# A change to a kernel

A Trainium2 kernel in raw Bass. Each change is traced through the code before it is run; then its result is given, and at the end why.

## The inputs

From the reference program:

~~~python
D_MODEL = 2048
BATCH = 1
SEQ = 256
DEPTH = 2
GRID_W = 64
CTX_LEN = 256
D_MLSTM = D_MODEL // 2
N_MLSTM_HEADS = 4
MLSTM_HEAD_DIM = D_MLSTM // N_MLSTM_HEADS
MLSTM_CHUNK = 64
QK_CONV = 3
N_DIR = 2
D_POOL = D_MODEL - D_MLSTM
POOL_WINDOWS = (2, 4, 8, 16)
N_POOL_GROUPS = len(POOL_WINDOWS)
POOL_GROUP_DIM = D_POOL // N_POOL_GROUPS
N_GATE = 2 * N_DIR * N_MLSTM_HEADS
N_IN_EVEN = 5 * D_MLSTM + N_GATE + 2 * D_POOL
EVEN_SPLITS = (D_MLSTM, 2 * D_MLSTM, 3 * D_MLSTM, 4 * D_MLSTM, 5 * D_MLSTM,
               5 * D_MLSTM + N_GATE, 5 * D_MLSTM + N_GATE + D_POOL)
D_SGU = D_MODEL
N_SGU_HEADS = 8
SGU_HEAD_DIM = D_SGU // N_SGU_HEADS
SGU_CHUNK = 128
N_IN_ODD = 3 * D_SGU
N_EVEN = (DEPTH + 1) // 2
N_ODD = DEPTH // 2
DEEPNORM_ALPHA = (2.0 * DEPTH) ** 0.25
DEEPNORM_BETA = (8.0 * DEPTH) ** -0.25
LN_EPS = 1e-5
DEPTH_2 = 1
PLE_DIM = 256
RMS_EPS = 1e-6
N_HEADS = 16
QK_NOPE_DIM = 128
QK_ROPE_DIM = 64
V_HEAD_DIM = 128
QK_HEAD_DIM = QK_NOPE_DIM + QK_ROPE_DIM
def setup_inputs(seed=0):
    out = dict(first_inputs(seed))
    for name, value in second_inputs(seed + 1).items():
        if name != "x":
            out[name + "_2"] = value
    return out
def setup_inputs(seed=0):
    import zlib
    import numpy as np
    out = dict(_drawn_inputs(seed))
    spreads = {}
    factors = {'ctx': 2.855,
     'conv_qk': 2.719,
     'b_igate': 64.0,
     'mh_norm_g': 5.963,
     'pool_scale': 4.221,
     'sgu_ln_g': 4.774,
     'sgu_ln_b': 7.933,
     'b_sp': 3.501,
     'b_gate_2': 8.0,
     'q_norm_2': 4.816,
     'kv_norm_2': 3.941,
     'b_rg_a_2': 64.0,
     'b_rg_x_2': 64.0,
     'ple_norm_2': 26.025,
     'conv_b_2': 5.63,
     'ffn_norm_2': 2.923}
    for name, (base, spread) in spreads.items():
        noise = np.random.default_rng([zlib.crc32(name.encode()), seed]).standard_normal(out[name].shape)
        drawn = base * np.exp(spread * noise) if base else spread * noise
        out[name] = __import__('jax').numpy.asarray(drawn.astype(out[name].dtype))
    for name, factor in factors.items():
        out[name] = (out[name] * factor).astype(out[name].dtype)
    return out
~~~

## The kernel

This version passes the check below. Parts that the changes do not touch are left out, as marked.

~~~python
from contextlib import ExitStack
import numpy as np
import concourse.bass as bass
from concourse import mybir
F32 = mybir.dt.float32
F32R = mybir.dt.float32r
U32 = mybir.dt.uint32
F16 = mybir.dt.float16
BF16 = mybir.dt.bfloat16
ALU = mybir.AluOpType
ACT = mybir.ActivationFunctionType
AX = mybir.AxisListType.X
# ... lines 13 to 32 left out
TG = 8
GR = 4
NG = KC // GR
BIG = 3.0e38
BARRED = -1.0e37
GATE_UP = 2.0 ** 15
# ... lines 39 to 95 left out
ADA = [("A", g, i, f) for g in range(NG) for i in range(8) for f in range(2)]
FIRST = (ADA[:30] + [("L", 0, 0, 0)] + ADA[30:37] + [("L", 0, 0, 1)] + ADA[37:45] + [("L", 1, 0, 0)]
         + ADA[45:52] + [("L", 1, 0, 1)] + ADA[52:] + [("L", g, 0, f) for g in (2, 3) for f in range(2)])
ROW_END = [[FIRST.index(("A", g, 4 * b + 3, 1)) for b in range(2)] for g in range(NG)]
# ... lines 100 to 142 left out
def program(nc, A, out):
    with ExitStack() as ctx:
# ... lines 145 to 158 left out
        mod = fixed("mod", [P, 96, 2], F32)
# ... lines 160 to 174 left out
        def S(name):
            if name not in sems:
                sems[name] = ctx.enter_context(nc.semaphore(name))
            return sems[name]
# ... lines 179 to 196 left out
        tc_ = zone("tmp_ctx", 66, [P, KC, T])
        tl_ = zone("tmp_lat", 82, [P, KC, T])
# ... lines 199 to 270 left out
        W = zone("peer_w", 32, [P, I2, T])
# ... lines 272 to 299 left out
        SPLITS = {
# ... lines 301 to 304 left out
            "pg": (xc, rt, "n2_hi", NG, "n2", 2)}
        block = ctx.enter_context(nc.Block())
        @block.sync
        def _(sp):
# ... lines 309 to 338 left out
            for g in range(NG):
                sp.wait_ge(S("final"), g + 1)
                sp.dma_start(out[:, g * GR:(g + 1) * GR, :], h[:, g * GR:(g + 1) * GR, :]).then_inc(S("out_done"), 16)
            sp.wait_ge(S("out_done"), 16 * NG)
# ... lines 343 to 355 left out
        def _(pool):
            def split_lo(name):
                if name in SPLITS:
                    pair, src, hi_name, before, done, n = SPLITS[name]
                    for g in range(n):
                        pool.wait_ge(S(hi_name), before + g + 1)
                        pool.tensor_tensor(flat(pair[1][:, g * GR:(g + 1) * GR, :]), flat(src[:, g * GR:(g + 1) * GR, :]),
# ... lines 363 to 395 left out
        def _(pe):
            def moving_ready(name, g):
# ... lines 398 to 401 left out
                else:
                    pe.wait_ge(S(done + "_dve"), sum(NG - e for e in earlier) + g - n + 1)
            def two_units(s, mv):
                for j, g in TURNS[s.name]:
# ... lines 406 to 420 left out
                    if j == 1 and g == NG - 1:
# ... lines 422 to 469 left out
            def v1_tokens():
                s = PLAN["v1"]
                pe.wait_ge(tile_free["D"], TILES + s.td)
                for j in range(s.npi):
                    n, block, g = s.n0 + j, j // NG, j % NG
# ... lines 475 to 495 left out
                    pe.wait_ge(tile_free["A"], TILES + s.ta)
# ... lines 497 to 517 left out
            def feature_sum(src, dst, ready, value, done):
                n = src.shape[1]
                for k in range(n):
                    if k % GR == 0 and (k == 0 or n == KC):
                        pe.wait_ge(S(ready), value + k // GR)
                    mm = pe.matmul(dst, ones, src[:, k, :], start=(k == 0), stop=(k == n - 1))
                mm.then_inc(S(done), 1)
            def ple_sums(a, b):
                pe.wait_ge(S("rms_t"), NG + b)
                for k in range(GR * a, GR * b):
                    if k % GR == 0:
                        pe.wait_ge(S("rms_in"), NG + 1 + k // GR)
                    mm = pe.matmul(bank[4][:, 0:T], ones, rq3[:, k, :], start=(k == 0), stop=(k == KC - 1),
                                   skip_group_check=True)
                if b == NG:
# ... lines 533 to 539 left out
            def ada_half(u, g, i, f):
                b = i // 4
                rows = bank[4 + b]
                if i % 4 == 0 and f == 0 and g:
                    pe.wait_ge(S("ada_rows"), 2 * (g - 1) + b + 1)
                for q in range(2):
                    k = 4 * (i % 4) + 2 * f + q
                    pe.matmul(rows[0:4, :], ch[:, k, :], hb[u][:, q * 512:(q + 1) * 512],
                              start=(k == 0), stop=False, skip_group_check=True)
                    mm = pe.matmul(rows[0:2, :], ch[:, k, 0:2], lb[u][:, q * 512:(q + 1) * 512],
                                   start=False, stop=(k == KC - 1), skip_group_check=True)
                mm.then_inc(half_done, 1)
            def ada_turn(g):
                pe.wait_ge(S("ada_rows"), 2 * g + 2)
                if g:
                    pe.wait_ge(S("mod_ready"), g)
# ... lines 556 to 571 left out
            for x, (kind, g, i, f) in enumerate(FIRST):
                u = x % NBUF
                for turned in range(NG - 1):
# ... lines 575 to 632 left out
            pe.wait_ge(S("mod_ready"), NG + 1)
# ... lines 634 to 641 left out
            pe.wait_ge(tile_free["A"], TILES + PLAN["poolw"].ta)
# ... lines 643 to 778 left out
            def att_transposes(hd):
# ... lines 780 to 782 left out
                for at_, src in ((P, 0), (T, P), (0, T)):
                    mm = pe.transpose(bank[2][:, at_:at_ + P], sm[hd % 2][:, src:src + P], ident)
# ... lines 785 to 838 left out
            pe.wait_ge(S("n1_ready"), NG)
# ... lines 840 to 863 left out
            pe.wait_ge(S("pu_ready"), NG)
# ... lines 865 to 869 left out
                pe.wait_ge(tile_free["A"], TILES + s.ta)
# ... lines 871 to 907 left out
                pe.wait_ge(tile_free["A"], TILES + s.ta - 1)
# ... lines 909 to 920 left out
                                    pe.wait_ge(tile_free["A"], TILES + s.ta)
# ... lines 922 to 932 left out
            pe.wait_ge(S("rms_t"), NG + 1)
            for j in range(2):
                for f in range(2):
                    b = (2 * (s.n0 + j) + f) % NBUF
                    pe.wait_ge(lo_done, 2 * (s.n0 + j) + f + 1)
                    if j == 0 and f == 1:
                        pe.wait_ge(S("rms_t"), NG + 2)
                    for t in range(4):
                        i = 8 * j + 4 * f + t
                        if j == 1 and i % 2 == 0:
                            pe.wait_ge(tile_free["A"], TILES + s.ta + i - 6)
                        for k in range(2):
                            for w, x in ((hb, 0), (hb, 1), (lb, 0)):
                                mm = pe.matmul(pp_tile(i),
                                               w[b][:, (2 * t + k) * P:(2 * t + k + 1) * P], pt_r[:, x, k, :],
                                               start=(k == 0 and w is hb and x == 0), stop=(k == 1 and w is lb),
                                               skip_group_check=True)
                    mm.then_inc(half_done, 1)
            pe.wait_ge(tile_free["A"], TILES + s.ta + 12)
            def pg_extra(it, j):
                if j == 0:
                    ple_sums(3, NG)
                    pe.wait_ge(tile_free["A"], TILES + PLAN["pg"].ta)
            run("pg", [xc], extra=pg_extra, early=True)
            acc_sum(bank[7][:, 0:T], 4, "rms_sum")
        @block.scalar
        def _(act):
            def hi(n, place, halves=(0, 1)):
                slot, loads, n_static = place
                act.wait_ge(slot_loaded[slot], 16 * loads)
                for f in halves:
                    b = (2 * n_static + f) % NBUF
                    act.wait_ge(half_done, 2 * n + f + 1)
                    act.activation(hb[b][:], ring[slot][:, f * HALF:(f + 1) * HALF], ACT.Copy).then_inc(hi_done, 1)
            def ahead(s, j, it, last):
                L = len(s.pattern)
                n = s.n0 + j + 1 + it * s.npi
                if j + 1 < s.npi:
                    u = s.u0 + s.npos[j + 1]
                    hi(n, (u % RING, u // RING + 1 + it * (L // RING), s.n0 + j + 1))
                elif not last:
                    u = s.u0 + s.npos[0]
                    hi(n, (u % RING, u // RING + 1 + (it + 1) * (L // RING), s.n0 + s.npi))
                else:
                    u = first_n_after(s)
                    if u is not None :
                        hi(n, (u % RING, u // RING + 1, s.n0 + s.npi * s.iters))
            def by_group(dst, src, func, ready, before, done):
                for g in range(NG):
                    act.wait_ge(S(ready), before + g + 1)
                    act.activation(flat(dst[:, g * GR:(g + 1) * GR, :]), flat(src[:, g * GR:(g + 1) * GR, :]), func
                                   ).then_inc(S(done), 1)
            roots = [0]
            def root(ap):
                roots[0] += 1
                act.preload_act_table(ACT.Sqrt)
                act.wait_ge(S("var_ready"), roots[0])
                act.activation(ap, ap, ACT.Sqrt).then_inc(S("root_done"), 1)
            def run(name, evac=None, first=(), mid=None, table=None, led=False):
                s = PLAN[name]
                def body(it, last):
                    for j in range(s.npi):
                        if j or not led:
                            ahead(s, j, it, last)
                        if j == 0 and table is not None and isinstance(it, int) and it == 0:
                            act.preload_act_table(table)
                        if evac is not None:
                            act.wait_ge(half_done, NBUF + 2 * (s.n0 + j + it * s.npi) + 2)
                            i = j + it * s.npi
                            evac(i, bank[(s.t0 + j) % TILES][:, 0:T]).then_inc(tile_free["A"], 1)
                        if first and isinstance(it, int) and it == 0 and j < len(first):
                            first[j]()
                iterations(act, s, body, mid, 1 if first or table is not None else 0)
            def at_chunk(t, i):
                if isinstance(i, int):
                    return t[:, i, :]
                return t[:, bass.ds(i, 1), :].rearrange("p a t -> p (a t)")
            act.wait_ge(S("cond_in"), 16)
            act.activation(flat(cond[:]), flat(cond[:]), ACT.Silu).then_inc(S("cond_ready"), 1)
            act.wait_ge(S("cond_ready"), 1)
            act.activation(ch[:, :, 0:2], cond[:], ACT.Copy).then_inc(S("cond_ready"), 1)
            act.wait_ge(S("init"), 1)
            s0 = PLAN["first"]
# ... lines 1016 to 1021 stand in the diff
                                   ).then_inc(S("xm_hi"), 1)
            for x in range(2 * NFIRST + 2):
                for g in range(NG):
                    for b in range(2):
                        if x == ROW_END[g][b] + 4:
                            act.wait_ge(half_done, NBUF + ROW_END[g][b] + 1)
                            ada_row(b)
                    if x == (ENDS[g] + 10 if g < 3 else 2 * NFIRST):
                        x_hi(g)
                u = s0.u0 + x // 2
                hi(x // 2, (u % RING, u // RING + 1, x // 2), (x % 2,))
# ... lines 1033 to 1042 stand in the diff
            run("v")
            act.wait_ge(S("gate_rows"), 2)
            act.activation(erow[:], erow[:], ACT.Exp, scale=-1.0).then_inc(S("rows_ready"), 1)
            def alpha_x():
                act.activation(flat(h[:]), flat(h[:]), ACT.Copy, scale=ALPHA).then_inc(S("ax0"), 1)
            run("k", first=(alpha_x,))
            run("q")
            act.wait_ge(tile_free["D"], TILES + PLAN["q"].td)
            act.activation(flat(kk[:]), flat(kk[:]), ACT.Silu).then_inc(S("qk_silu"), 1)
            act.wait_ge(tile_free["D"], TILES + PLAN["o"].td)
            act.activation(flat(qq[:]), flat(qq[:]), ACT.Silu).then_inc(S("qk_silu"), 1)
            act.preload_act_table(ACT.Sigmoid)
            s = PLAN["o"]
            for j in range(s.npi):
                ahead(s, j, 0, True)
                if j % 4 == 3:
                    act.wait_ge(half_done, NBUF + 2 * (s.n0 + j) + 2)
                    for t in range(2):
                        for q in range(2):
                            act.activation(sigo[:, t, j // 4 * 2 + q, :],
                                           bank[(s.t0 + 2 * (j // 4) + t) % TILES][:, q * T:(q + 1) * T], ACT.Sigmoid
                                           ).then_inc(tile_free["A"], 1)
            run("zm", lambda i, ps: act.activation(at_chunk(silm, i), ps, ACT.Silu), table=ACT.Silu)
            run("up")
            run("zp", lambda i, ps: act.activation(at_chunk(silp, i), ps, ACT.Silu), table=ACT.Silu)
            act.preload_act_table(ACT.Exp)
            act.wait_ge(S("pooled"), 1)
            for b in range(NH):
                act.wait_ge(S("bc_done"), b + 1)
                act.activation(flat(mb[:, 2 * b:2 * b + 2, :]), bank[4 + b][:], ACT.Copy).then_inc(S("bc_kept"), 1)
            act.wait_ge(S("bc_kept"), NH)
            act.wait_ge(S("scan_in"), 1)
            act.wait_ge(plain_done, PLAN["poolw"].p0 + 1)
            def weights(i):
                hd, d = i // 2, i % 2
                if i >= 2:
                    act.wait_ge(S("num_done"), i - 1)
                for t in range(4):
                    ins = act.activation(pt[i % 2][:, t, :], mb[:, i, :], ACT.Exp, scale=-1.0,
                                         bias=acol[:, d, t, hd:hd + 1])
                ins.then_inc(S("gexp"), 1)
            def forward_h(hd):
                act.wait_ge(S("den_f"), hd + 1)
                for c in range(2):
                    ins = act.activation(hk[:, hd, c, :], bank[c][:, 0:T], ACT.Copy, scale=dcol[:, 0, c:c + 1])
                ins.then_inc(S("h_half"), 1)
            def y_hi(g):
                act.wait_ge(S("y0"), g + 1)
                act.activation(flat(xl[0][:, g * GR:(g + 1) * GR, :]), flat(y0[:, g * GR:(g + 1) * GR, :]), ACT.Copy
                               ).then_inc(S("y0_hi"), 1)
            weights(0)
            weights(1)
            forward_h(0)
            y_hi(0)
            weights(2)
            weights(3)
            weights(4)
            forward_h(1)
            y_hi(1)
            weights(5)
            weights(6)
            forward_h(2)
            weights(7)
            root(hvar[:, 0:3, :])
            forward_h(3)
            root(hvar[:, 3:4, :])
            y_hi(2)
            y_hi(3)
            run("out0")
            act.dma_start(sgr[:], A["sgr"]).then_inc(S("sgr_in"), 16)
            ahead(PLAN["v1"], 0, 0, False)
            by_group(sq0, h, ACT.Square, "ln0_c", 0, "ln0_in")
            root(rstd[:])
            by_group(xl[0], tx, ACT.Copy, "xm1_tmp", 0, "xm1_hi")
            run("v1", led=True)
            run("u1", lambda i, ps: act.activation(at_chunk(uu, i), ps, ACT.Copy), first=(lambda: root(vrs[:]),))
            run("z1", lambda i, ps: act.activation(at_chunk(zz, i), ps, ACT.Silu), table=ACT.Silu)
            by_group(yh[0], uu, ACT.Copy, "y1", 0, "y1_hi")
            run("out1")
            ahead(PLAN["cc"], 0, 0, False)
# ... lines 1123 to 1146 left out
            act.activation(lam_s[:], lam_s[:], ACT.Exp, scale=-1.0).then_inc(S("lam_exp"), 1)
            def att_exp(hd):
                act.wait_ge(S("att_max"), hd + 1)
                for t, a, n in ((1, 0, T), (0, T, P)):
                    act.activation(sm[hd % 2][:, a:a + n], bank[(4, 7)[hd % 2]][:, a:a + n], ACT.Exp, scale=SCALE,
                                   bias=mx[:, 2 * (hd % 4) + t:2 * (hd % 4) + t + 1],
# ... lines 1153 to 1178 left out
            def rnn_sigmoids(c):
                act.wait_ge(S("rg_done"), c + 1)
                b = bank[5 + c % 2]
                act.activation(b[:, 0:T], b[:, 0:T], ACT.Sigmoid, bias=V("b_ra", c))
                act.activation(b[:, T:2 * T], b[:, T:2 * T], ACT.Sigmoid, bias=V("b_rx", c)).then_inc(S("rg_r"), 1)
# ... lines 1184 to 1203 left out
            for j in range(s.npi):
# ... lines 1205 to 1213 left out
                act.activation(ps, ps, ACT.Sigmoid, bias=V("b_gate", j)).then_inc(S("ga_gate"), 1)
# ... lines 1215 to 1218 left out
            def group_hi(dst, src, ready, done, g):
                act.wait_ge(S(ready), g + 1)
                act.activation(flat(dst[:, g * GR:(g + 1) * GR, :]), flat(src[:, g * GR:(g + 1) * GR, :]), ACT.Copy
# ... lines 1222 to 1225 left out
            run("gr", lambda i, ps: act.activation(at_chunk(xr, i), ps, ACT.Sigmoid, bias=gate_bias(16 + i)),
# ... lines 1227 to 1263 left out
                                       ACT.Gelu_apprx_tanh).then_inc(tile_free["A"], 1)
# ... lines 1265 to 1271 left out
                        act.activation(W[:, u, :], ps[:, 0:T], ACT.Gelu_apprx_tanh).then_inc(tile_free["A"], 1)
# ... lines 1273 to 1291 left out
                            act.wait_ge(tile_free["A"], TILES + s.ta)
# ... lines 1293 to 1296 left out
                act.wait_ge(tile_free["A"], TILES + s.ta - 1)
# ... lines 1298 to 1300 left out
            def rest_hi(g):
                act.wait_ge(S("rms_t"), NG + g + 1)
# ... lines 1303 to 1311 left out
                                   ).then_inc(tile_free["A"], 2)
# ... lines 1313 to 1342 left out
        def _(dve):
            seq_sem = S("dve_seq")
            seq = [0, 0]
            def go(ins):
                seq[0] += 1
                return ins.then_inc(seq_sem, 1)
# ... lines 1349 to 1418 left out
            def mcol(i, s):
                return mod[:, i, s:s + 1] if isinstance(i, int) else \
                    mod[:, bass.ds(i, 1), s:s + 1].rearrange("p a s -> p (a s)")
            def lo(pair, src, hi_name, value, done):
                dve.wait_ge(S(hi_name), value)
                dve.tensor_tensor(pair[1], src, pair[0].bitcast(F32), ALU.subtract).then_inc(S(done), 1)
            def lo_group(name, g):
                pair, src, hi_name, before, done, n = SPLITS[name]
                dve.wait_ge(S(hi_name), before + g + 1)
                dve.tensor_tensor(group(pair[1], g), group(src, g), group(pair[0], g).bitcast(F32), ALU.subtract
                                  ).then_inc(S(done + "_dve"), 1)
            def lo_rest(name):
                for g in range(SPLITS[name][5], NG):
                    lo_group(name, g)
            def unit_lo(name, j):
                s = PLAN[name]
                n = s.n0 + j
                if j - 1 not in LO_DVE[name]:
                    dve.wait_ge(lo_done, 2 * n)
                for f in range(2):
                    b = (2 * n + f) % NBUF
                    dve.wait_ge(hi_done, 2 * n + f + 1)
                    dve.tensor_tensor(lb[b][:], ring[(s.u0 + s.npos[j]) % RING][:, f * HALF:(f + 1) * HALF],
                                      hb[b][:].bitcast(F32), ALU.subtract).then_inc(lo_done, 1)
            def log1p(z, w, w2, acc):
                go(dve.tensor_scalar(w, z, 2.0, None, ALU.add)); sync()
                go(dve.reciprocal(w, w)); sync()
                go(dve.tensor_tensor(w, w, z, ALU.mult)); sync()
                go(dve.tensor_tensor(w2, w, w, ALU.mult)); sync()
                go(dve.tensor_scalar(acc, w2, 1.0 / 15, None, ALU.mult)); sync()
                for k in range(6, 0, -1):
                    go(dve.scalar_tensor_tensor(acc, acc, 1.0 / (2 * k + 1), w2, ALU.add, ALU.mult)); sync()
                go(dve.scalar_tensor_tensor(acc, acc, 1.0, w, ALU.add, ALU.mult)); sync()
                go(dve.tensor_scalar(acc, acc, 2.0, None, ALU.mult)); sync()
            def inv_sqrt(dst, total, n, eps):
                go(dve.tensor_scalar(dst, total, 1.0 / n, eps, ALU.mult, ALU.add))
                event("var_ready")
                dve.wait_ge(S("root_done"), events["var_ready"])
                go(dve.reciprocal(dst, dst)); sync()
            def group(t, g):
                return t[:, g * GR:(g + 1) * GR, :]
            def layer_norm(x, total, sum_sem, centred, each, name, meanwhile, behind):
                dve.wait_ge(S(sum_sem), 1)
                for g in range(NG):
                    dve.scalar_tensor_tensor(group(x, g), bc(total[0][:, 0:T], GR), -1.0 / D, group(x, g),
                                             ALU.mult, ALU.add).then_inc(S(centred), 1)
                dve.wait_ge(S(centred), NG)
                meanwhile()
                dve.wait_ge(S(sum_sem), 2)
                inv_sqrt(rstd[:], total[1][:, 0:T], D, LN_EPS)
                for g in range(NG):
                    go(dve.tensor_tensor(group(x, g), group(x, g), bc(rstd[:], GR), ALU.mult))
                    if g:
                        lo_group(behind, g - 1)
                    sync()
                    for c in range(g * GR, (g + 1) * GR):
                        each(c)
                    event(name)
                lo_group(behind, NG - 1)
            def acc_start():
                go(dve.memset(hacc[:], 0.0)); sync()
            def add_acc(x, s, i):
                dve.wait_ge(tile_free["D"], TILES + s.td + i)
                return dve.tensor_tensor(hacc[:], hacc[:], x, ALU.add)
            def add_square(x, s, i):
                sync()
                dve.wait_ge(tile_free["D"], TILES + s.td + i)
                go(dve.tensor_tensor(hsq[:], x, x, ALU.mult)); sync()
                return dve.tensor_tensor(hacc[:], hacc[:], hsq[:], ALU.add)
            def acc_done(s):
                dve.wait_ge(tile_free["D"], TILES + s.td + s.npi * s.iters * s.tiles)
                event("h_acc")
            def event(name):
                sync()
                dve.memset(tick[:], 0.0).then_inc(S(name), 1)
                dve.wait_ge(S(name), events.setdefault(name, 0) + 1)
                events[name] += 1
            events = {}
            for i, (sem_, n) in enumerate(((half_done, NBUF), (tile_free["D"], TILES), (tile_free["A"], TILES),
                                           (S("v_tok"), 1), (S("g_done"), 2), (S("g_used"), 2),
                                           (S("init"), 1))):
                dve.memset(rstd[:, i:i + 1], 0.0).then_inc(sem_, n)
            dve.wait_ge(S("cond_ready"), 2)
            dve.tensor_tensor(ch[:, :, 2:4], cond[:], ch[:, :, 0:2].bitcast(F32), ALU.subtract).then_inc(S("cond_lo"), 1)
            def modulated(g):
                dve.wait_ge(S("ada_cols"), g + 1)
                if g == 0:
                    dve.wait_ge(S("vec_in"), 16)
                for b, first, one in ((0, 16, 1.0), (1, 0, 0.0)):
                    cols = bank[6][:, 16 * b:16 * b + 16].rearrange("p (c s) -> p c s", s=4)
                    part = mod[:, first + GR * g:first + GR * (g + 1), :]
                    bias = V("ada_b", first + GR * g, GR).unsqueeze(2).to_broadcast([P, GR, 2])
# ... lines 1511 to 1522 stand in the diff
            for x in range(2 * NFIRST + 1):
                for g in range(NG):
                    if x == (ENDS[g] + 6 if g < 3 else 2 * NFIRST):
                        modulated(g)
                    if x == (ENDS[g] + 11 if g < 3 else 2 * NFIRST):
                        x_lo(g)
                if x < 2 * NFIRST:
                    b = x % NBUF
                    dve.wait_ge(hi_done, x + 1)
                    dve.tensor_tensor(lb[b][:], ring[x // 2 % RING][:, x % 2 * HALF:(x % 2 + 1) * HALF],
                                      hb[b][:].bitcast(F32), ALU.subtract).then_inc(lo_done, 1)
            dve.wait_ge(half_done, NBUF + 2 * NFIRST)
            dve.wait_ge(S("xm_lead"), 2 * NG)
            for t in range(4):
                for m in range(2):
                    dve.tensor_copy(vst[:, t, m, :], bank[t][:, m * T:(m + 1) * T]).then_inc(S("v_lead"), 1)
            ada_start(0)
            s = PLAN["gates"]
            dve.wait_ge(half_done, NBUF + 2 * s.n0 + 2)
            for m in range(2):
                a = T - m * T
                ps = bank[7][:, m * T:(m + 1) * T]
                go(dve.tensor_scalar(gi[:, a:a + T], ps[0:64, 0:T], vec[0:64, VOFF["gate_b"]:VOFF["gate_b"] + 1], None,
                                     ALU.add))
                dve.tensor_copy(gf[:, a:a + T], ps[64:128, 0:T]).then_inc(tile_free["D"], 1)
            dve.wait_ge(tile_free["D"], TILES + 2)
            go(dve.tensor_scalar(gf[:], gf[:], vec[0:64, VOFF["gate_b"] + 1:VOFF["gate_b"] + 2], None, ALU.add)); sync()
            go(dve.scalar_tensor_tensor(gt[:], gf[:], -1.0, gf[:], ALU.mult, ALU.max))
            event("gate_abs")
            s = sv = PLAN["v"]
            def v_out(i):
                dve.wait_ge(S("vt_done"), i + 1)
                dve.tensor_copy(vv[:, :, i // 2, (i % 2) * P:(i % 2 + 1) * P], bank[6][:].rearrange("p (t f) -> p t f", t=4)
                                ).then_inc(S("v_tok"), 1)
            def v_step(j):
                if j >= 1:
                    ada(sv, j, 0)
                dve.wait_ge(half_done, NBUF + 2 * (sv.n0 + j) + 2)
                for m in range(2):
                    dve.tensor_copy(vst[:, j, m, :], bank[(sv.t0 + 2 * j + m) % TILES][:, 0:T]
                                    ).then_inc(tile_free["D"], 1)
                v_out(j + 1)
                if j < 1:
                    ada(sv, j, 0)
            v_out(0)
            dve.wait_ge(S("gate_exp"), 1)
            log1p(gw[:], gt[:], gp[:], gq[:])
            v_step(0)
            go(dve.tensor_scalar(gf[:], gf[:], 0.0, None, ALU.min)); sync()
            go(dve.tensor_tensor(gf[:], gf[:], gq[:], ALU.subtract))
            go(dve.memset(gp[:], 0.0)); sync()
            def scan(dst, src, other, op, init):
                go(dve.tensor_tensor_scan(dst[0:4, :], src[0:4, :], other[0:4, :], init, op, op))
                go(dve.tensor_tensor_scan(dst[32:36, T - 1::-1], src[32:36, T - 1::-1], other[32:36, T - 1::-1],
                                          init, op, op)); sync()
                go(dve.tensor_tensor_scan(dst[32:36, 2 * T - 1:T - 1:-1], src[32:36, 2 * T - 1:T - 1:-1],
                                          other[32:36, 2 * T - 1:T - 1:-1], dst[32:36, 0:1], op, op)); sync()
            scan(gt, gf, gp, ALU.add, 0.0)
            go(dve.tensor_tensor(gi[:], gi[:], gt[:], ALU.subtract))
            event("gate_rows")
            v_step(1)
            scan(gw, gi, gi, ALU.max, 0.0)
            go(dve.tensor_copy(mrow[:], gw[:, T:2 * T]))
            go(dve.tensor_tensor(erow[:], gw[:, T:2 * T], gt[:, T:2 * T], ALU.add))
            sync()
            go(dve.tensor_scalar(erow[:], erow[:], -88.0, None, ALU.max))
            event("gate_rows")
            for j in range(2, 4):
                v_step(j)
            def conv3(name, dst, i, ps, a):
                go(dve.tensor_scalar(at(dst, i, a, a + T), ps, vcol(name, 8 + i), None, ALU.mult)); sync()
                go(dve.scalar_tensor_tensor(at(dst, i, a + 1, a + T), ps[:, 0:T - 1], vcol(name, i),
                                            at(dst, i, a + 1, a + T), ALU.mult, ALU.add)); sync()
                return dve.scalar_tensor_tensor(at(dst, i, a, a + T - 1), ps[:, 1:T], vcol(name, 16 + i),
                                                at(dst, i, a, a + T - 1), ALU.mult, ALU.add)
            dve.wait_ge(S("gate_cols"), 1)
            go(dve.tensor_copy(acol[:].rearrange("p d t h -> p (d t h)"), bank[5][:, 0:32]))
            event("scan_in")
            s = PLAN["k"]
            def k_body(it):
# ... lines 1603 to 1625 left out
            go(dve.tensor_tensor(mod[:, 32:48, 0], bank[4][:, 96:112], V("ada_b", 32, KC), ALU.add))
            go(dve.tensor_tensor(mod[:, 48:64, 0], bank[4][:, 80:96], V("ada_b", 48, KC), ALU.add))
            go(dve.scalar_tensor_tensor(mod[:, 64:80, 0], bank[4][:, 64:80], 1.0, V("ada_b", 64, KC), ALU.add, ALU.add))
            dve.wait_ge(S("gate_cols"), 2)
            go(dve.tensor_copy(ecol[:].rearrange("p d t h -> p (d t h)"), bank[5][:, 32:48]))
            event("mod_ready")
# ... lines 1632 to 1646 left out
            dve.wait_ge(tile_free["A"], TILES + PLAN["poolw"].ta)
# ... lines 1648 to 1747 left out
            def residual(name, col):
                s = PLAN[name]
                acc_start()
                def evac(i, ps, _):
                    go(dve.scalar_tensor_tensor(at(h, i), ps, mcol(col + i, 0), at(h, i), ALU.mult, ALU.add)); sync()
# ... lines 1753 to 1758 left out
            go(dve.tensor_tensor(mod[:, 64:80, 0], bank[4][:, 112:128], mod[:, 64:80, 0], ALU.add)); sync()
            go(dve.tensor_tensor(mod[:, 64:80, 1], mod[:, 64:80, 0], V("pln_g", 0, KC), ALU.mult))
            go(dve.tensor_tensor(mod[:, 48:64, 1], mod[:, 64:80, 0], V("pln_b", 0, KC), ALU.mult)); sync()
            go(dve.tensor_tensor(mod[:, 48:64, 1], mod[:, 48:64, 1], mod[:, 48:64, 0], ALU.add)); sync()
            def body(c):
                go(dve.tensor_scalar(tx[:, c, :], h[:, c, :], mcol(64 + c, 1), mcol(48 + c, 1), ALU.mult, ALU.add))
# ... lines 1765 to 1769 left out
            go(dve.tensor_scalar(mod[:, 64:80, 0], V("pln_g", 0, KC), ALPHA, None, ALU.mult))
            go(dve.tensor_scalar(mod[:, 48:64, 0], V("pln_b", 0, KC), ALPHA, None, ALU.mult)); sync()
            def scaled_h(c):
                go(dve.tensor_scalar(h[:, c, :], h[:, c, :], mcol(64 + c, 0), mcol(48 + c, 0), ALU.mult, ALU.add))
            s = PLAN["v1"]
            for j in range(s.npi):
# ... lines 1776 to 1779 left out
                if j % NG == NG - 1:
                    block = j // NG
# ... lines 1782 to 1806 left out
            dve.wait_ge(tile_free["A"], TILES + PLAN["z1"].ta)
# ... lines 1808 to 1821 left out
            for g in range(NG):
# ... lines 1823 to 1826 left out
                dve.wait_ge(tile_free["A"], TILES + PLAN["z1"].ta + GR * (g + 1))
# ... lines 1828 to 1831 left out
            go(dve.tensor_tensor(mod[:, 80:96, 0], bank[4][:, 144:160], V("ada_b", 80, KC), ALU.add)); sync()
            residual("out1", 80)
            def cc_vectors():
                go(dve.tensor_tensor(mod[:, 64:80, 0], V("pln_g", 16, KC), V("attn_n", 0, KC), ALU.mult))
                go(dve.tensor_tensor(mod[:, 48:64, 0], V("pln_b", 16, KC), V("attn_n", 0, KC), ALU.mult))
            def body(c):
                go(dve.tensor_scalar(rt[:, c, :], h[:, c, :], mcol(64 + c, 0), mcol(48 + c, 0), ALU.mult, ALU.add))
# ... lines 1839 to 1846 left out
            def add_squares(g):
                dve.wait_ge(S("rms_in"), g + 1)
                go(dve.tensor_tensor(group(rq, 0), group(rq, 0), group(rq, g), ALU.add)); sync()
                if g == NG - 1:
# ... lines 1851 to 1988 left out
            def conv4(i, ps, _):
                x = at(xcv, i)
                go(dve.tensor_scalar(x, ps, vcol("conv_w", 48 + i), vcol("conv_b", i), ALU.mult, ALU.add)); sync()
                for j in (2, 1, 0):
                    ins = dve.scalar_tensor_tensor(at(xcv, i, 3 - j, T), ps[:, 0:T - 3 + j], vcol("conv_w", 16 * j + i),
                                                   at(xcv, i, 3 - j, T), ALU.mult, ALU.add)
                    if j:
                        go(ins); sync()
                return ins
# ... lines 1998 to 2037 left out
            dve.wait_ge(tile_free["A"], TILES + PLAN["gr"].ta)
            for g in range(NG):
# ... lines 2040 to 2042 left out
            dve.wait_ge(tile_free["A"], TILES + PLAN["ro"].ta)
# ... lines 2044 to 2046 left out
            def split_lo(name, g):
                pair, src, hi_name, before, done, _ = SPLITS[name]
                lo([group(pair[0], g), group(pair[1], g)], group(src, g), hi_name, before + g + 1, done + "_dve")
# ... lines 2050 to 2103 left out
            def top16(rows, vals, idx, split=()):
                for r in range(2):
                    for k, (x, v, _) in enumerate(zip(rows, vals, idx)):
# ... lines 2107 to 2110 left out
                    for k, (x, v, i) in enumerate(zip(rows, vals, idx)):
# ... lines 2112 to 2115 left out
                    if r == 0:
                        for k, (x, v, _) in enumerate(zip(rows, vals, idx)):
# ... lines 2118 to 2185 left out
            for r in range(2):
# ... lines 2187 to 2202 left out
                def gated(i, rows, r=r):
# ... lines 2204 to 2206 left out
                    w_ = W[:, 0:rows, i * TG:(i + 1) * TG]
                    ins = dve.scalar_tensor_tensor(w_, ps[:, 0:rows, :], 1.0 / GATE_UP, w_, ALU.mult, ALU.mult)
                    if rows < I2:
                        ins = dve.tensor_scalar(W[:, rows:I2, i * TG:(i + 1) * TG], ps[:, rows:I2, :], 1.0 / GATE_UP,
                                                None, ALU.mult)
                    ins.then_inc(S("g_used"), 1)
                def u_gate(u, built, n, r=r, s=s):
                    if built == 0:
                        dve.wait_ge(tile_free["A"], TILES + s.ta + u + 1)
# ... lines 2216 to 2220 left out
                                      ).then_inc(tile_free["A"], 1)
# ... lines 2222 to 2245 left out
                dve.wait_ge(tile_free["A"], TILES + PLAN[f"peer_v{r}"].ta)
# ... lines 2247 to 2270 left out
            dve.wait_ge(tile_free["A"], TILES + PLAN["pp"].ta + PLAN["pp"].npi * PLAN["pp"].tiles)
# ... lines 2272 to 2315 left out
def layout(a):
# ... lines 2317 to 2347 left out
    rows = {"v": ada[4, 0:4], "k": ada[3], "q": ada[2, 0:4], "o": ada[2, 4:8], "zm": ada[2, 8:12], "up": ada[2, 12:16]}
    ow = we[:, cols["o"]:cols["o"] + m].reshape(4, 4, P, 2, 512).transpose(3, 0, 2, 1, 4).reshape(8, P, UNIT)
    put("o", ow, rows["o"])
    for name in ("v", "k", "q", "zm", "up", "zp"):
        put(name, units(we[:, cols[name] + (512 if name == "v" else 0):cols[name] + m]), rows.get(name))
# ... lines 2353 to 2358 left out
    vw = wo[:, D:2 * D].reshape(NG, GR, P, 4, 512).transpose(3, 0, 2, 1, 4).reshape(16, P, UNIT)
# ... lines 2360 to 2407 left out
    return {"w": w, "rgw": rgw, "sgr": sgr, "vec": vecs, "con": con, "con2": con2, "cond": cond, "xT": feature_major(a["x"][0]),
            "ctxT": feature_major(a["ctx"][0]), "pT": feature_major(a["p_2"][0, 0])}
# ... lines 2410 to 2421 left out
~~~

## The check

Each version is built for the chip and then run in the instruction-level simulator with its race detector on. The run must end, and the outputs must be finite and agree with the reference within bounds. A version can fail by a data race, a semaphore race, a deadlock, NaN or inf, wrong values, a read of memory that it has not written, or a refusal by the build. The simulator fills memory that was never written with NaN and refuses most reads of bytes that still belong to an earlier tile.

## Change 1, to the kernel above

~~~diff
--- before.py
+++ after.py
@@ -1016,6 +1016,13 @@
             def ada_row(b):
                 act.activation(arow[:, b, :], bank[4 + b][0:4, :], ACT.Copy).then_inc(S("ada_rows"), 1)
             def x_hi(g):
+                act.wait_ge(S("mod_ready"), g + 1)
+                act.wait_ge(S(f"x_in{g}"), 32)
+                for src, s, tmp in ((h, 0, tl_), (tc_, 1, tc_)):
+                    for c in range(GR * g, GR * (g + 1)):
+                        ins = act.activation(tmp[:, c, :], src[:, c, :], ACT.Identity, bias=mod[:, c, s:s + 1],
+                                             scale=mod[:, 16 + c, s:s + 1])
+                    ins.then_inc(S("xm_tmp"), 1)
                 for m, (pair, src) in enumerate(((xl, tl_), (xc, tc_))):
                     act.wait_ge(S("xm_tmp"), 2 * g + m + 1)
                     act.activation(flat(pair[0][:, g * GR:(g + 1) * GR, :]), flat(src[:, g * GR:(g + 1) * GR, :]), ACT.Copy
@@ -1033,10 +1040,11 @@
                 if x == 4:
                     act.dma_start(con[:], A["con"]).then_inc(S("con_in"), 16)
                     act.dma_start(vec[:], A["vec"]).then_inc(S("vec_in"), 16)
-                if x == 8:
-                    act.dma_start(h[:], A["xT"]).then_inc(S("x_in"), 16)
-                if x == 12:
-                    act.dma_start(tc_[:], A["ctxT"]).then_inc(S("ctx_in"), 16)
+                for g in range(NG):
+                    if x == (8, 20, 36, 52)[g]:
+                        rows = slice(GR * g, GR * (g + 1))
+                        act.dma_start(h[:, rows, :], A["xT"][:, rows, :]).then_inc(S(f"x_in{g}"), 16)
+                        act.dma_start(tc_[:, rows, :], A["ctxT"][:, rows, :]).then_inc(S(f"x_in{g}"), 16)
             run("gates")
             act.wait_ge(S("gate_abs"), 1)
             act.activation(gw[:], gt[:], ACT.Exp, scale=-1.0).then_inc(S("gate_exp"), 1)
@@ -1511,12 +1519,6 @@
                     go(dve.scalar_tensor_tensor(part, cols[:, :, 0:2], one, bias, ALU.add, ALU.add)); sync()
                     go(dve.tensor_tensor(part, cols[:, :, 2:4], part, ALU.add))
                 event("mod_ready")
-                for x, s, tmp, name in ((h, 0, tl_, "x_in"), (tc_, 1, tc_, "ctx_in")):
-                    if g == 0:
-                        dve.wait_ge(S(name), 16)
-                    for c in range(GR * g, GR * (g + 1)):
-                        go(dve.tensor_scalar(tmp[:, c, :], x[:, c, :], mcol(16 + c, s), mcol(c, s), ALU.mult, ALU.add))
-                    event("xm_tmp")
             def x_lo(g):
                 for m, (pair, src) in enumerate(((xl, tl_), (xc, tc_))):
                     lo([group(pair[0], g), group(pair[1], g)], group(src, g), "xm_hi", 2 * g + m + 1, "xm_lead")
~~~

### Trace

1. The diff, hunk by hunk.
 - ACT `x_hi(g)`: adds waits on `mod_ready` and `x_in{g}`. Adds 8 activations per group that write `tl_` (from `h`) and `tc_` (in place), with `mod` columns as bias and scale. Adds one `xm_tmp` increment per source.
 - ACT load loop: the whole-tensor DMAs at x = 8 and 12 become four pairs at x = 8, 20, 36, 52. Each pair increments a shared `x_in{g}`. `x_in` and `ctx_in` disappear.
 - DVE `modulated(g)`: loses the `x_in`/`ctx_in` waits, the 8 `tensor_scalar` per group and the two `event("xm_tmp")`.

2. Is each DMA issued before ACT itself waits for it? The DMAs and the wait sit on one in-order ACT stream, so a wait ahead of its DMA would hang. `FIRST` places ADA[:30] at 0..29, an L at 30, ADA[30:37] at 31..37, an L at 38, ADA[37:45] at 39..46, an L at 47, ADA[45:52] at 48..54, an L at 55, ADA[52:] at 56..67 and four L at 68..71. The last ADA half of group g is ADA[16g+15], which gives positions 15, 32, 50, 67. These equal `ROW_END[g][1]`. The definition of `ENDS` is left out. Its name and its uses (`ENDS[g] + 6`, `+ 10`) fit 15, 32, 50. Then `x_hi` runs at x = 25, 42, 60 and at 2*NFIRST = 72 for the last group. The DMAs are at 8, 20, 36, 52, each earlier by at least 17 turns. Even with `ENDS` a few turns smaller the order holds. x = 52 is inside `range(2 * NFIRST + 2)`.

3. Does the wait value cover both loads? Two DMAs give 16 each on `x_in{g}` and the wait is for 32. The Trainium skill's DMA page warns that two in-flight DMAs sharing a semaphore make a partial count meaningless. Here nothing waits for 16, and the full 32 needs every increment of both. Each group has its own semaphore, so group g+1 cannot fill group g's count. Closed by `act.wait_ge(S(f"x_in{g}"), 32)`.

4. Are the DMA shapes legal? `h` is indexed `h[:, g * GR:(g + 1) * GR, :]` against `out[:, g * GR:(g + 1) * GR, :]` at the end of the kernel. `h[:]` took `A["xT"]` whole, and the context came the same way through `feature_major`. The slices [P, 4, 256] match on both sides with contiguous 4 KiB rows per partition. Partitions stay in dim 0.

5. Does a later DMA overwrite chunks in use? At x = 36 group 2 (chunks 8..11) is loaded while ACT may already have written chunks 0..3 of `tc_` at x = 25. The ranges are disjoint. At x = 52 chunks 12..15 are loaded, and ACT has touched only 0..7. The in-place write of group 3 comes at x = 72 after `x_in3` reaches 32. No chunk is loaded twice. What held the `tmp_ctx` and `h` bytes before is not printed, but every new load starts no earlier than x = 8, where `h` started before, and the first `tc_` load moves from x = 12 to x = 8. An earlier tenant of `tc_` between those two turns would have to be in left-out lines. The printed turns 8..11 only run `hi`, which writes `hb` from `ring`, and `ada_row`, which writes `arow`.

6. Is `mod` landed when ACT reads it? For g = 0, DVE writes `part = mod[:, first + GR * g:...]` with first = 16 (one = 1.0) and first = 0. Then comes `event("mod_ready")`, which does `sync()` before its tick increments. Only the DVE raises `mod_ready` in the printed lines: 1..4 here, and 5 later. ACT waits for g + 1. It reads `mod[:, c, s]` as bias and `mod[:, 16 + c, s]` as scale for c in 4g..4g+3, exactly the columns finished. The old form was `x * mcol(16 + c, s) + mcol(c, s)`, and scale * in + bias is the same. Source `h` takes s = 0 and context s = 1, unchanged. While ACT reads group g, `modulated(g + 1)` writes other columns, and the printed later writes to `mod` start at column 32.

7. Are the operands legal? Scale and bias are [P, 1] F32 SBUF slices; `scale=dcol[:, 0, c:c + 1]` and `bias=acol[...]` are used in the same way. The ScalarE page gives the affine as one fused multiply-add, with pointer operands allowed. Identity is listed with a 1 ULP budget, and cheap functions are in every set. No PSUM is involved. The rounding differs from two roundings on the DVE, but far from any bound.

8. The `xm_tmp` count. Increments now come from ACT: for g = 0, after chunk 3 of `tl_` (value 1) and after chunk 3 of `tc_` (value 2). Group 1 gives 3, 4 and group 3 gives 7, 8. The waits are `2 * g + m + 1`: 1, 2, then 3, 4, up to 7, 8. One increment stands for four activations. The earlier three need to be finished too, and the ScalarE queue is strict FIFO as the PSUM page states; the increment is attached to the engine instruction, so it fires on its completion. The copy that reads all four chunks waits for it. All increments are from one engine in order. The removed `event("xm_tmp")` used its own key in `events`, so no other DVE event value shifts.

9. Does the DVE still get ordered reads? `x_lo` subtracts `pair[0]` from `tl_`/`tc_` after waiting `xm_hi` at 2g+m+1. That increment is on the ACT copy, which itself waited for `xm_tmp`. ACT's writes and, through `x_in{g}`, the DMA are therefore before the DVE read. The DVE's dropped waits on `x_in` and `ctx_in` guarded the removed reads and in-place writes of `tc_` in the printed lines, and through `xm_tmp` also ACT's later rewrite of `h` in `alpha_x`. The later DVE use of `h` in `residual` needs ordering behind `alpha_x`, which increments `ax0`; the consuming wait is left out and is unchanged by this diff. Whether a left-out line still waits on the old `x_in` or `ctx_in` cannot be seen.

10. Is `alpha_x` safe? It rewrites `h` in place on ACT after `run("v")`. Its predecessors reading `h` used to be on the DVE and are now on ACT, each behind an `xm_tmp` wait that ACT passed (8 in total). All four loads were also waited for on ACT. Closed.

11. Could the extra wait close a cycle? ACT at x = 25 waits for `mod_ready` 1. The DVE raises it at its x = 21, after subtractions for x up to 20, which need `hi_done` 21. ACT has issued `hi` through x = 24 by then. `modulated(0)` needs `ada_cols` from PE, which needs `ada_rows` 2, raised by `ada_row` at ROW_END + 4 = 11 and 19. For the last group ACT stands at x = 72 with all 72 halves converted, and the DVE reaches x = 72 after its last subtraction, then raises `mod_ready` 4. It next waits in `x_lo(3)` for `xm_hi` 7, which ACT gives. The old code waited at the same ACT turn for `xm_tmp`, which itself followed `mod_ready`, so no later event is demanded. No cycle.

12. Semaphores: two names go and four come, a net of +2. The total cannot be formed from the printed lines. No SBUF or PSUM is added.

13. Weighing. No fault follows from the printed lines. The riskiest access is ACT's read of `mod` and of freshly loaded `h`/`tc_` chunks in `x_hi`. It closes with `act.wait_ge(S("mod_ready"), g + 1)` and the full-count wait on `x_in{g}`. What remains open is an unseen user of the old semaphore names and the unseen `ENDS`. The forecast is a pass.

Verdict before the run: it passes the check (chance of passing: 88 in 100).

### Result

The version passed the check. It also gave the right result on a Trainium2 chip.

## Why change 1 passed

A near version failed with a semaphore race:

~~~text
SemaphoreRace: Activation (I-22807) waits for semaphore $200 x_in >= 16, which can be met by Activation (I-22749) (incremented it to 16) and also by Activation (I-22791) (incremented it to 32): on hardware the wait may pass after either.
~~~

From that version to this one:

~~~diff
--- before.py
+++ after.py
@@ -1018,6 +1018,5 @@
             def x_hi(g):
                 act.wait_ge(S("mod_ready"), g + 1)
-                act.wait_ge(S("x_in"), 16 * (g + 1))
-                act.wait_ge(S("ctx_in"), 16 * (g + 1))
+                act.wait_ge(S(f"x_in{g}"), 32)
                 for src, s, tmp in ((h, 0, tl_), (tc_, 1, tc_)):
                     for c in range(GR * g, GR * (g + 1)):
@@ -1045,6 +1044,6 @@
                     if x == (8, 20, 36, 52)[g]:
                         rows = slice(GR * g, GR * (g + 1))
-                        act.dma_start(h[:, rows, :], A["xT"][:, rows, :]).then_inc(S("x_in"), 16)
-                        act.dma_start(tc_[:, rows, :], A["ctxT"][:, rows, :]).then_inc(S("ctx_in"), 16)
+                        act.dma_start(h[:, rows, :], A["xT"][:, rows, :]).then_inc(S(f"x_in{g}"), 16)
+                        act.dma_start(tc_[:, rows, :], A["ctxT"][:, rows, :]).then_inc(S(f"x_in{g}"), 16)
             run("gates")
             act.wait_ge(S("gate_abs"), 1)
~~~

The easiest place to break was the wait in `x_hi`. For group 0, with x = 25 as its likely turn (`ENDS` is not printed), ACT has issued the loads of x = 8 and of x = 20, and no wait on them stands between.

The near version put both groups on one semaphore: `then_inc(S("x_in"), 16)` against `wait_ge(S("x_in"), 16 * (g + 1))`. The message says its `x_in >= 16` can be met by I-22749 or by I-22791. These are likely the `h` loads of groups 0 and 1. The Trainium skill's DMA page states the same hazard: a later DMA's early engine completions can fill an earlier one's count, so the wait passes while chunks 0 to 3 are still landing. The `ctx_in` line has the same form, though the message names only `x_in`.

This version gives each group its own `x_in{g}`. Its only printed increments are the group's two loads, 16 + 16, and `act.wait_ge(S(f"x_in{g}"), 32)` asks for the total. No subset and no other group's DMA can reach 32, so sharing between the two loads is harmless. The deciding rule comes from the message and the DMA page. `mod_ready` >= g + 1 and `xm_tmp` 1 to 8 guard the columns and the temporaries.

The trace in hindsight. The forecast was right. Step 3 decided it: the full 32, one semaphore per group, nothing waiting for 16. Recounted: `FIRST` ends its rows at 15, 32, 50 and 67; the gaps from load to `x_hi` are 17, 22, 24 and 20 turns, given the assumed `ENDS`; `xm_tmp` reaches 8. Steps 2 and 11 rested on that left-out `ENDS`, step 5 on the unseen earlier tenants of `tc_`, and step 9 on unseen users of `x_in` and `ctx_in`. The simulator pass settles for the check that no left-out wait hangs on the old names and that no race comes from the earlier load of `tc_`. The chip run gave the right result.

To carry over. When one load is split into several that are in flight together, check that each wait asks for the full sum of its semaphore's increments up to the last one it needs, and that every later piece's increment on the same semaphore is ordered after that wait or after the increments that the wait counts.
